# A change to a kernel

A Trainium2 kernel in raw Bass. Each change is traced through the code before it is run; then its result is given, and at the end why.

## The inputs

From the reference program:

~~~python
D_MODEL = 1024
BATCH = 1
SEQ = 512
DEPTH = 1
GRID_W = 64
CTX_LEN = 256
HY_WIDTH = 512
ML_HEADS = 4
ML_DK = 64
ML_DV = 128
ML_WIDTH = ML_HEADS * ML_DV
MIX_WIDTH = HY_WIDTH + ML_WIDTH
HY_COLS = 3 * HY_WIDTH
QK_COLS = ML_HEADS * ML_DK
N_GATES = 4 * ML_HEADS
ML_COLS = 2 * QK_COLS + 2 * ML_WIDTH + N_GATES
IN_COLS = HY_COLS + ML_COLS
SHORT_W = 3
FILTER_EMB = 33
FILTER_HIDDEN = 64
DECAY_TARGET = 1e-2
FAST_DECAY_PCT = 0.3
SLOW_DECAY_PCT = 1.5
CHUNK = 128
GATE_CAP = 15.0
N_EXPERTS = 16
EXPERT_FF = 2048
CAP_FACTOR = 2
EPS = 1e-6
kernel_name = 'hyena_mlstm_ec_moe_diffusion_block'
_drawn_inputs = setup_inputs
def setup_inputs(seed: int = 0) -> dict:
    key = jax.random.key(seed)
    ks = iter(jax.random.split(key, 40))
    def nrm(shape, scale):
        return scale * jax.random.normal(next(ks), shape, jnp.float32)
    D, E, F, H = D_MODEL, N_EXPERTS, EXPERT_FF, ML_HEADS
    f_bias = jnp.linspace(3.0, 6.0, H, dtype=jnp.float32)[None, :]
    ml_gate_b = jnp.concatenate([nrm((DEPTH, H), 0.1), f_bias + nrm((DEPTH, H), 0.1),
                                 nrm((DEPTH, H), 0.1), f_bias + nrm((DEPTH, H), 0.1)], axis=-1)
    return {
        'x': nrm((BATCH, SEQ, D), 1.0),
        'c': nrm((BATCH, D), 1.0),
        'ctx': nrm((BATCH, CTX_LEN, D), 1.0),
        'c_ctx': nrm((D,), 1.0),
        'w_mod': nrm((DEPTH, D, 6 * D), D ** -0.5),
        'b_mod': nrm((DEPTH, 6 * D), 0.01),
        'pre_norm1': 1.0 + nrm((DEPTH, D), 0.05),
        'post_norm1': 1.0 + nrm((DEPTH, D), 0.05),
        'pre_norm2': 1.0 + nrm((DEPTH, D), 0.05),
        'post_norm2': 1.0 + nrm((DEPTH, D), 0.05),
        'w_in': nrm((DEPTH, D, IN_COLS), D ** -0.5),
        'conv_w': nrm((DEPTH, SHORT_W, HY_COLS), SHORT_W ** -0.5),
        'conv_b': nrm((DEPTH, HY_COLS), 0.01),
        'filt_w1': nrm((DEPTH, FILTER_EMB, FILTER_HIDDEN), FILTER_EMB ** -0.5),
        'filt_b1': nrm((DEPTH, FILTER_HIDDEN), 0.1),
        'filt_w2': nrm((DEPTH, FILTER_HIDDEN, FILTER_HIDDEN), FILTER_HIDDEN ** -0.5),
        'filt_b2': nrm((DEPTH, FILTER_HIDDEN), 0.1),
        'filt_w3': nrm((DEPTH, FILTER_HIDDEN, FILTER_HIDDEN), FILTER_HIDDEN ** -0.5),
        'filt_b3': nrm((DEPTH, FILTER_HIDDEN), 0.1),
        'filt_w4': nrm((DEPTH, FILTER_HIDDEN, 2 * HY_WIDTH), 0.02),
        'filt_freq': 1.0 + nrm((DEPTH, FILTER_HIDDEN), 0.05),
        'hyena_bias': nrm((DEPTH, HY_WIDTH), 0.5),
        'ml_gate_b': ml_gate_b,
        'ml_norm': 1.0 + nrm((DEPTH, ML_WIDTH), 0.05),
        'w_out': nrm((DEPTH, MIX_WIDTH, D), MIX_WIDTH ** -0.5),
        'w_router': nrm((DEPTH, D, E), D ** -0.5),
        'w_exp_gate': nrm((DEPTH, E, D, F), D ** -0.5),
        'w_exp_up': nrm((DEPTH, E, D, F), D ** -0.5),
        'w_exp_down': nrm((DEPTH, E, F, D), F ** -0.5),
    }
def setup_inputs(seed=0):
    import zlib
    import numpy as np
    out = dict(_drawn_inputs(seed))
    spreads = {}
    factors = {'post_norm2': 2.71}
    for name, (base, spread) in spreads.items():
        noise = np.random.default_rng([zlib.crc32(name.encode()), seed]).standard_normal(out[name].shape)
        drawn = base * np.exp(spread * noise) if base else spread * noise
        out[name] = jnp.asarray(drawn.astype(out[name].dtype))
    for name, factor in factors.items():
        out[name] = (out[name] * factor).astype(out[name].dtype)
    return out
~~~

## The kernel

This version passes the check below. Parts that the changes do not touch are left out, as marked.

~~~python
import math
from contextlib import ExitStack
import numpy as np
import concourse.bass as bass
from concourse import mybir
F32 = mybir.dt.float32
ALU = mybir.AluOpType
ACT = mybir.ActivationFunctionType
AX = mybir.AxisListType
D, L, LC = 1024, 512, 256
P = 128
KD = D // P
NLT, NCT = L // P, LC // P
NTT = NLT + NCT
HY, DK, DV, NH = 512, 64, 128, 4
# ... lines 16 to 24 left out
CH = 512
# ... lines 26 to 84 left out
def block_kernel(nc, A, out):
    ctx = ExitStack()
    with ctx:
# ... lines 88 to 203 left out
        OWN_HOME = {6: moe[:, 1024:5120], 23: yacc[:, :], 9: fr[:, 3072:7168]}
# ... lines 205 to 231 left out
        d_x, d_pos, d_ctx, d_row, d_gate, d_wr = map(sem, ["d_x", "d_pos", "d_ctx", "d_row", "d_gate", "d_wr"])
# ... lines 233 to 248 left out
        S = {n: sem(n) for n in names}
        SLOT_OF = [3, 7, 6, 5, 0, 1, 4, 2]
        NPAIR = E // 2
        TILES = []
# ... lines 253 to 256 left out
        NTI = len(TILES)
        LAST = [t for t in TILES if t[0] != "d"] + [t for t in TILES if t[0] == "d"]
# ... lines 259 to 269 left out
        racc = slot(6, 0, 2048)
        def done_count(kind, i):
            return DONE.index((kind, i)) + 1
        w_mod, w_in, w_out = A["w_mod"][0], A["w_in"][0], A["w_out"][0]
        N_VEC1, N_VEC2 = 8, 7
        hy_bank, qk_bank, kc_bank, v_bank, usp_bank = {}, {}, {}, {}, {}
        ksp_bank, htl_bank, htc_bank = {}, {}, {}
        TAPS = [(1, 0), (1, 2), (0, 0), (0, 2), (0, 1), (0, 3), (1, 1), (1, 3)]
        def mb_bank(h, d):
            return (4, 4, 2, 5)[h] + d
        SCORE_BANK = [2, 3, 1, 4]
        def head_tile(n):
            p, r = divmod(n, 2 * NLT)
            return 2 * p + r % 2, r // 2
        INV_BANK = [0, 1, 0, 1]
        O_BANK = [6, 7, 0, 0]
        PART_BANK = [5, 5, 5, 6]
        usq = moe[:, 3072:3584].rearrange("p (c n) -> p c n", n=DV)
        def folded(c, w):
            if c < 2:
                return usp[:, w, (c + w) % 2, :]
            return ksp[:, w, c - 2, 0, :]
        block = ctx.enter_context(nc.Block())
        @block.sync
        def _(sp):
            def rows(dst, r, src, n):
                sp.dma_start(dst[r:r + n, :], src.rearrange("(a b) -> a b", b=P)).then_inc(d_vec2, 16)
            sp.dma_start(cst[:, :], A["cst"]).then_inc(d_cst, 16)
            sp.dma_start(dlb, A["dl"]).then_inc(d_cst, 16)
            sp.wait_ge(S["g_ms"], 1)
            sp.dma_start(vr2[R_CW:R_CW + 36, :],
                         A["conv_w"][0].rearrange("w (a b) -> (w a) b", b=P)).then_inc(d_vec2, 16)
            rows(vr2, R_CB, A["conv_b"][0], 12)
            rows(vr2, R_MLN, A["ml_norm"][0], 4)
            for half in range(2):
                sp.dma_start(fw3[FH * half:FH * (half + 1), :], A["filt_w3"][0]).then_inc(d_fw, 16)
            for half in range(2):
                sp.dma_start(fw4[FH * half:FH * (half + 1), :], A["filt_w4"][0]).then_inc(d_taps, 16)
            sp.dma_start(hyb[0:1, :], A["hyena_bias"]).then_inc(d_taps, 16)
            sp.dma_start(slot(5, 0, 2048), A["dft"]).then_inc(d_dft, 16)
            def weight(n):
                kind, i, at = LOADS[n]
                before = [t[0:2] for t in LOADS[:n] if t[2] == at]
                if before:
                    sp.wait_ge(S["p_w"], done_count(*before[-1]))
                dst = slot(at)
                if kind == "m":
                    r, kp = divmod(i, 4)
                    src = w_mod[kp * 2 * P:(kp + 1) * 2 * P, r * 2048:(r + 1) * 2048]
                    dst = dst.rearrange("p (k n) -> p k n", k=2)
                elif kind == "i":
                    src, dst = w_in[:, i * CH:(i + 1) * CH], dst.rearrange("p (k n) -> p k n", k=KD)
                else:
                    src, dst = w_out[:, i * CH:(i + 1) * CH], dst.rearrange("p (k n) -> p k n", k=KD)
                sp.dma_start(dst, src.rearrange("(k p) n -> p k n", p=P)).then_inc(d_w[at], 16)
            ROWS_BEHIND = {("i", 0): (0, 1), ("i", 1): (2, 3, 4, 5, 6, 7), ("i", 2): (8, 9, 10, 11, 12),
                           ("i", 3): (13, 14), ("i", 4): (15,)}
            def row_part(h):
                if h == 2:
                    sp.wait_ge(S["p_htl"], KD)
                if h >= 3:
                    sp.wait_ge(S["v_mod"], h - 2)
                r, k = divmod(h, KD)
                sp.dma_start(ROW_HOME[h % 3], w_mod[k * P:(k + 1) * P, (r + 1) * 2048:(r + 2) * 2048])\
                    .then_inc(d_home[h % 3], 16)
            def expert_tile(i, pair, order=TILES):
                kind, st = order[i]
                e2, q = divmod(st, 4)
                first = isinstance(pair, int) and pair == 0
                r = ring_turn(i, first) % NSLOT
                dst, loaded = slot(SLOT_OF[r]), d_ring[r]
                if first and i in OWN_HOME:
                    dst, loaded = OWN_HOME[i], d_home[list(OWN_HOME).index(i)]
                ex = 2 * pair + e2
                if kind == "d":
                    src = A["w_exp_down"][0, bass.ds(ex, 1), q * CH:(q + 1) * CH, :]
                    src = src.rearrange("o (p k) n -> p (o k) n", p=P)
                    dst = dst.rearrange("p (k n) -> p k n", k=4)
                else:
                    w = A["w_exp_gate" if kind == "g" else "w_exp_up"]
# ... lines 350 to 355 stand in the diff
                if kind == "d":
                    sp.wait_ge(S["p_dn"], 8 * pair + st + 1)
                else:
                    sp.wait_ge(S["p_gu"], 16 * pair + 2 * st + (1 if kind == "g" else 2))
            for n in range(len(LOADS)):
                if n == 2:
                    sp.dma_start(cx, A["ctx"][0].rearrange("(c p) n -> p c n", p=P)).then_inc(d_ctx, 16)
                    sp.dma_start(x3, A["x"][0].rearrange("(c p) n -> p c n", p=P)).then_inc(d_x, 16)
                    sp.dma_start(xn, A["pos"].rearrange("(c p) n -> p c n", p=P)).then_inc(d_pos, 16)
                if n == 4:
                    sp.dma_start(wgate_sb, w_in[:, 6 * CH:6 * CH + 16].rearrange("(k p) n -> p k n", p=P))\
                        .then_inc(d_gate, 16)
                    sp.dma_start(gb, A["ml_gate_b"][0].partition_broadcast(P)).then_inc(d_gate, 16)
                if LOADS[n][0:2] == ("o", 1):
                    sp.wait_ge(S["p_inv"], NCH)
                    expert_tile(1, 0)
                weight(n)
                for h in ROWS_BEHIND.get(LOADS[n][0:2], ()):
                    row_part(h)
                if LOADS[n][0:2] == ("i", 4):
                    sp.wait_ge(S["v_mod"], NROW)
                    sp.dma_start(idft_home, A["idft"]).then_inc(d_inv, 16)
            sp.wait_ge(S["p_w"], done_count("i", 5))
            expert_tile(0, 0)
            sp.wait_ge(S["p_num"], 16)
            expert_tile(2, 0)
            expert_tile(3, 0)
            sp.wait_ge(S["v_grow"], 2)
            sp.dma_start(wr.rearrange("p (a b) e -> p a (b e)", b=2), A["w_router"][0].rearrange("(a p b) e -> p a (b e)", p=P, b=2)).then_inc(d_wr, 16)
            expert_tile(9, 0)
            sp.wait_ge(S["p_num"], NH * NLT)
            sp.wait_ge(S["v_hn"], NLT)
            expert_tile(6, 0)
            sp.wait_ge(S["p_w"], len(DONE))
            expert_tile(4, 0)
            expert_tile(5, 0)
            expert_tile(7, 0)
            sp.wait_ge(S["p_lg"], NLT)
            sp.wait_ge(S["p_g1"], 5)
            expert_tile(8, 0)
            expert_tile(23, 0)
            in_ring = [i for i in range(NTI) if i not in OWN_HOME]
            for n, i in enumerate(in_ring):
                used(i, 0)
                if n + NSLOT < len(in_ring):
                    expert_tile(in_ring[n + NSLOT], 0)
                else:
                    expert_tile(n + NSLOT - len(in_ring), 1)
            with sp.Fori(1, NPAIR - 1) as j:
                for i in range(NTI):
                    used(i, j)
                    expert_tile((i + NSLOT) % NTI, j if i + NSLOT < NTI else j + 1)
            for i in range(NTI - NSLOT):
                used(i, NPAIR - 1, LAST)
                expert_tile(i + NSLOT, NPAIR - 1, LAST)
            for c in range(NLT - 1):
                sp.wait_ge(S["v_res"], c + 1)
                sp.dma_start(out[0, c * P:(c + 1) * P, :], y3[:, c, :]).then_inc(d_out, 16)
            for half in range(2):
                h = slice(half * CH, (half + 1) * CH)
                sp.wait_ge(S["v_res"], NLT + half)
                sp.dma_start(out[0, (NLT - 1) * P:L, h], y3[:, NLT - 1, h]).then_inc(d_out, 16)
            sp.wait_ge(d_out, 16 * (NLT + 1))
        @block.gpsimd
        def _(pool):
            g = nc.gpsimd
            g.memset(vr2, 0.0).then_inc(S["g_ms"], 1)
            g.memset(brow, 0.0).then_inc(S["g_zero"], 1)
            g.memset(prow, 0.0).then_inc(S["g_zero"], 1)
            g.memset(moe[:, 5632:5888], 0.0).then_inc(S["g_zero"], 1)
            g.memset(epsc, EPS).then_inc(S["g_zero"], 1)
            for r, n, src in ((R_C, 8, A["c"][0]), (R_CC, 8, A["c_ctx"]), (R_PRE1, 8, A["pre_norm1"][0]),
                              (R_PRE2, 8, A["pre_norm2"][0]), (R_BMOD, 48, A["b_mod"][0])):
                pool.dma_start(vr1[r:r + n, :], src.rearrange("(a b) -> a b", b=P)).then_inc(d_vec1, 16)
            for n, src in enumerate((A["pre_norm2"][0], A["b_mod"][0, 3 * D:4 * D], A["b_mod"][0, 4 * D:5 * D])):
                pool.dma_start(vr3[4 * n:4 * n + 4, :], src.rearrange("(a b) -> a b", b=2 * P)).then_inc(d_vec1, 16)
            pool.wait_ge(S["g_zero"], 2)
            for i, (o, norm) in enumerate(((2 * D, "post_norm1"), (5 * D, "post_norm2"))):
                r = 64 * i
                pool.dma_start(brow[r:r + 33:32, :], A["b_mod"][0, o:o + D].rearrange("(a n) -> a n", a=2)).then_inc(d_row, 16)
# ... lines 436 to 469 left out
        def _(pe):
# ... lines 471 to 789 left out
            def numerators(n):
# ... lines 791 to 794 left out
                for i, h in enumerate(heads):
                    po = DK * (h % 2)
                    own = slice((h // 2) * (DV + 1), (h // 2 + 1) * (DV + 1))
                    carried = cstate[po:po + DK, :, :, :].rearrange("p d s n -> p (d s) n")
                    mm(B[5 + 2 * i][:, 0:2 * (DV + 1)].rearrange("p (d n) -> p d n", d=2),
                       qt[po:po + DK, h // 2, c * P:(c + 1) * P], carried[:, c:8 - c:7 - 2 * c, own], start=True, stop=True)
# ... lines 801 to 936 left out
                for k in range(4):
                    for c in range(NLT):
                        dk = 4 * g + k
                        x = mm(B[6 + g][:, k * P:(k + 1) * P], x3[:, c, pair_rows(dk)], psel[:, c, :],
                               start=(c == 0), stop=(c == NLT - 1))
                x.then_inc(S["p_xs"], 1)
            def gather_quarter(q, ks=(0, 1)):
                for k in ks:
                    for c in range(NLT):
                        if q == 0 and k == 0:
                            pe.wait_ge(S["v_slot"], 3 + c)
                        x = mm(B[FIRST_BANK[q]][:, k * P:(k + 1) * P], x3[:, c, pair_rows(2 * q + k)], psel[:, c, :],
                               start=(c == 0), stop=(c == NLT - 1))
                if ks[-1] == 1:
                    x.then_inc(S["p_xs"], 1)
            def expert_pair(jm, first, last):
                def ring_tile(kind, st):
                    i = (LAST if last else TILES).index((kind, st))
                    if first and i in OWN_HOME:
                        n = list(OWN_HOME).index(i)
                        pe.wait_ge(d_home[n], 16 * (len(range(n, NROW, 3)) + 1))
                        return OWN_HOME[i]
                    n, r = divmod(ring_turn(i, first), NSLOT)
                    count = NTI // NSLOT * jm + NTI // NSLOT + n + 1
                    pe.wait_ge(d_ring[r], 16 * count)
                    return slot(SLOT_OF[r])
                def weights_turned():
                    pe.wait_ge(S["g_sel"], 2 * jm + 4)
                    for c in range(NLT):
                        x = tr(B[4][:, c * P:(c + 1) * P], pw[:, c, :], idn)
                    x.then_inc(S["p_pwt"], 1)
                def gate_up(e2):
                    for q in range(4):
                        if last and e2 == 1 and q == 1:
                            pe.wait_ge(S["v_yacc"], 8 * jm + 8)
                            weights_turned()
                        if last and e2 == 1 and q in (2, 3):
                            accumulator(q - 2)
                        wg = ring_tile("g", 4 * e2 + q).rearrange("p (k n) -> p k n", k=2)
                        if e2 == 0 and first:
                            if q == 0:
                                gather_quarter(0)
                                gather_quarter(1, (0,))
                            elif q < 3:
                                gather_quarter(q + 1)
                            pe.wait_ge(S["a_xs" if q % 2 else "v_xs"], 2 * (q // 2) + 2)
                        if e2 == 0 and q == 0 and not first:
                            pe.wait_ge(S["v_xs"], 4 * jm + 8)
                        if e2 == 0 and q == 2 and not first:
                            pe.wait_ge(S["a_xs"], 4 * jm + 8)
                        def products(w, up):
                            for k in range(2):
                                for n in range(4):
                                    if last and e2 == 1 and (q, k, n, up) == (0, 0, 2, 1):
                                        pe.wait_ge(S["a_hdt"], 2 * jm + 4)
                                    rows = slice(CAP, P) if n % 2 else slice(0, CAP)
                                    x = mm(B[2 * up + n // 2][rows, :], xst[:, 2 * q + k, CAP * e2:CAP * (e2 + 1)],
                                           w[:, k, n * CH:(n + 1) * CH],
                                           start=(q == 0 and k == 0), stop=(q == 3 and k == 1))
                            x.then_inc(S["p_gu"], 1)
                        products(wg, 0)
                        if e2 == 0 and first and q == 0:
                            gather_quarter(1, (1,))
                        products(ring_tile("u", 4 * e2 + q).rearrange("p (k n) -> p k n", k=2), 1)
                def turn(e2, m):
                    pe.wait_ge(S["v_hid"], 4 * jm + 4 + 2 * e2 + m + 1)
                    b = 3 if m else 4
                    for k in range(4):
                        x = tr(B[b][:, k * P:(k + 1) * P], hid[:, m, k:CH:4], idn)
                    x.then_inc(S["p_ht"], 1)
                def down(e2):
                    turned = S["v_hdt" if e2 else "a_hdt"]
                    src = hdl if last and e2 else hdt
                    own = last and e2 == 1
                    bank = LAST_DOWN if own else 5
                    for q in range(4):
                        if q % 2 == 0:
                            pe.wait_ge(turned, 2 * jm + 2 + q // 2 + 1)
                        if q == 0 and not (first and e2 == 0) and not own:
                            pe.wait_ge(S["a_ye"], 4 * jm + 4 + 2 * e2)
# ... lines 1017 to 1022 stand in the diff
                                       wd[:, k, half * CH:(half + 1) * CH],
                                       start=(q == 0 and k == 0), stop=(q == 3 and k == 3))
                        x.then_inc(S["p_dn"], 1)
                        if last and e2 == 0 and q == 0:
                            pe.wait_ge(S["a_pwt"], jm + 2)
                            turn(1, 0)
                        if last and e2 == 0 and q == 1:
                            turn(1, 1)
                            accumulator(2)
                        if last and e2 == 0 and q == 2:
# ... lines 1033 to 1039 stand in the diff
                gate_up(0)
                if first:
                    turn(0, 0)
                else:
                    scatter(jm, range(0, 6))
                    turn(0, 0)
                    scatter(jm, range(6, 8))
                turn(0, 1)
                if last:
                    gate_up(1)
                    down(0)
                    down(1)
                    return
                down(0)
                gate_up(1)
                weights_turned()
                pe.wait_ge(S["v_sel"], 4 * jm + 12)
                if not first:
                    pe.wait_ge(S["v_yacc"], 8 * jm + 8)
                gather_half(jm, 1)
                pe.wait_ge(S["a_pwt"], jm + 2)
                turn(1, 0)
                gather_half(jm, 0)
                turn(1, 1)
                down(1)
            def accumulator(n):
                c, half = divmod(n, 2)
                mm(B[SCATTER_BANK[n]][:, :], idn, y3[:, c, half * CH:(half + 1) * CH], start=True, stop=False)
            def scatter(jm, ns):
                for n in ns:
                    c, half = divmod(n, 2)
                    if n == 0:
                        pe.wait_ge(S["a_pwt"], jm + 1)
                        pe.wait_ge(S["a_ye"], 4 * jm + 4)
                    if n >= 2:
                        pe.wait_ge(S["v_yacc"], 8 * jm + n - 1)
                    mm(B[6 + half][:, :], pwt[:, c, :], ye[:, half * CH:(half + 1) * CH],
                       start=True, stop=True).then_inc(S["p_sca"], 1)
            expert_pair(-1, True, False)
            with pe.Fori(0, NPAIR - 2) as jm:
                expert_pair(jm, False, False)
            expert_pair(NPAIR - 2, False, True)
            pe.wait_ge(S["a_ye"], 4 * NPAIR - 1)
            for n in range(2 * NLT):
                c, half = divmod(n, 2)
                if n == 1:
                    pe.wait_ge(S["v_ye"], 1)
                if n == 4:
                    accumulator(7)
                mm(B[SCATTER_BANK[n]][:, :], pwt[:, c, :], ye[:, half * CH:(half + 1) * CH],
                   start=False, stop=True).then_inc(S["p_sca"], 1)
        @block.scalar
        def _(act):
            a = nc.scalar
            act.dma_start(zft[0:FEMB, :], A["zft"]).then_inc(d_filt, 16)
            act.dma_start(fw1[0:FEMB, :], A["filt_w1"][0]).then_inc(d_filt, 16)
            act.wait_ge(S["g_ms"], 1)
            for n, name in enumerate(("filt_b1", "filt_b2", "filt_b3", "filt_freq")):
                act.dma_start(vr2[R_FB + n:R_FB + n + 1, :].rearrange("p (h n) -> p h n", h=2),
                              A[name].unsqueeze(1).broadcast_to([1, 2, FH])).then_inc(d_vec2, 16)
            for half in range(2):
                act.dma_start(fw2[FH * half:FH * (half + 1), :], A["filt_w2"][0]).then_inc(d_fw, 16)
            done = [0]
            def link(ins):
                done[0] += 1
                ins.then_inc(S["a_ch"], 1)
                act.wait_ge(S["a_ch"], done[0])
            act.wait_ge(d_cst, 32)
            for c in range(NLT):
                a.activation(dcy[:, c, :], dlb, ACT.Exp, scale=cst[:, C_TC + c:C_TC + c + 1]).then_inc(S["a_dec"], 1)
            for n in range(3):
                act.wait_ge(S["v_arg"], n + 1)
                a.activation(fh, fa, ACT.Sin, scale=TURN).then_inc(S["a_fil"], 1)
            act.wait_ge(S["v_vt"], 2)
            a.activation(mcur[:, 0:16], v1t[:, R_C:R_C + 16], ACT.Tanh, scale=0.5).then_inc(S["a_th"], 1)
            def odd_part(n, p_done, dst, banks, used):
                act.wait_ge(p_done, 2 * n + 1)
                a.activation(dst, B[banks[n][0]][:, :], ACT.Copy).then_inc(used, 1)
            def filter_odd(n):
                odd_part(n, S["p_ksp"], ksp[:, n % 2, n // 2, 1, :], ksp_bank, S["a_ksp"])
            def squares(t):
# ... lines 1121 to 1153 left out
            for m in range(4):
                act.wait_ge(S["p_qk"], m + 1)
                dst = (qt if m < 2 else kt)[:, m % 2, :]
                a.activation(dst, B[qk_bank[m]][:, :], ACT.Copy, scale=DK ** -0.5 if m < 2 else 1.0)\
# ... lines 1158 to 1279 left out
            def expert_pair(j, last):
# ... lines 1281 to 1287 left out
                def results(e2):
                    act.wait_ge(S["p_dn"], 8 * j + 4 * e2 + 4)
                    own = last and e2 == 1
                    for half in range(1 if own else 2):
                        a.activation(ye[CAP * e2:CAP * (e2 + 1), half * CH:(half + 1) * CH],
                                     B[LAST_DOWN if own else 5][CAP * half:CAP * (half + 1), :], ACT.Copy).then_inc(S["a_ye"], 1)
# ... lines 1294 to 1330 left out
        def _(dve):
# ... lines 1332 to 1394 left out
            for t in range(NTT):
                src = cx[:, t, :] if t < NCT else x3[:, t - NCT, :]
                dst = cx[:, t, :] if t < NCT else xn[:, t - NCT, :]
                v.tensor_scalar(dst, src, rst[:, t:t + 1], None, ALU.mult).then_inc(S["v_xn"], 1)
# ... lines 1399 to 1421 left out
            def turned(b, i0, w):
# ... lines 1423 to 1428 left out
            for w in range(2):
                link(v.tensor_tensor(two(aff1[:, w, 0, :]), turned(1, 2, w), two(v1t[:, R_BMOD + 8:R_BMOD + 16]), ALU.add))
                link(stt(aff1[:, w, 0, :], aff1[:, w, 0, :], 1.0, v1t[:, R_PRE1:R_PRE1 + 8], ALU.add, ALU.mult))
                x = v.tensor_tensor(two(aff1[:, w, 1, :]), turned(1, 0, w), two(v1t[:, R_BMOD:R_BMOD + 8]), ALU.add)
# ... lines 1433 to 1445 left out
            def conv(n):
# ... lines 1447 to 1452 left out
                dst = (x0t[:, m, :], ut[:, m, :], ctmp[:, m % 2, :])[i]
                w = [v2t[:, R_CW + 12 * s + n:R_CW + 12 * s + n + 1] for s in range(3)]
                link(v.tensor_scalar(dst, src[:, :], w[1], v2t[:, R_CB + n:R_CB + n + 1], ALU.mult, ALU.add))
                link(stt(dst[:, 1:L], src[:, 0:L - 1], w[0], dst[:, 1:L], ALU.mult, ALU.add))
                x = stt(dst[:, 0:L - 1], src[:, 1:L], w[2], dst[:, 0:L - 1], ALU.mult, ALU.add)
                if i < 2:
                    x.then_inc(S["v_conv"], 1)
                else:
                    link(x)
                    v.tensor_tensor(ut[:, m, :], ut[:, m, :], dst, ALU.mult).then_inc(S["v_conv"], 1)
# ... lines 1463 to 1497 left out
            for n in range(7):
                s = 1 << n
                src, dst = atp[:, n % 2, :], atp[:, 1 - n % 2, :]
                link(v.tensor_tensor(dst[0:32, 64:192], src[0:32, 64:192], src[0:32, 64 - s:192 - s], ALU.max))
                link(v.tensor_tensor(dst[32:64, 64:192], src[32:64, 64:192], src[32:64, 64 + s:192 + s], ALU.max))
# ... lines 1503 to 1545 left out
            v.tensor_tensor(two(aff2[:, 1, :]), turned(0, 2, 0), two(v1t[:, R_BMOD + 24:R_BMOD + 32]),
# ... lines 1547 to 1689 left out
            link(v.tensor_tensor(two(aff2[:, 0, :]), turned(6, 0, 0), two(v1t[:, R_BMOD + 32:R_BMOD + 40]), ALU.add))
# ... lines 1691 to 1695 left out
            for c in range(NLT):
# ... lines 1697 to 1712 left out
                if c == 0:
                    dve.wait_ge(d_wr, 16)
# ... lines 1715 to 1779 left out
            def scattered(jm, n):
                c, half = divmod(n, 2)
                dve.wait_ge(S["p_sca"], 8 * jm + n + 1)
                dst = y3[:, c, half * CH:(half + 1) * CH]
                v.tensor_tensor(dst, dst, B[6 + half][:, :], ALU.add).then_inc(S["v_yacc"], 1)
            def expert_pair(jm, first, last):
                def hidden(e2, m):
                    if m == 0:
                        dve.wait_ge(S["p_gu"], 16 * jm + 16 + 8 * e2 + 8)
                    dve.wait_ge(S["a_sil"], 4 * jm + 4 + 2 * e2 + m + 1)
                    v.tensor_tensor(hid[:, m, :], sil[:, m, :], B[2 + m][:, :], ALU.mult).then_inc(S["v_hid"], 1)
                def turned_hidden(m):
                    dve.wait_ge(S["p_ht"], 4 * jm + 4 + 2 + m + 1)
                    v.tensor_copy((hdl if last else hdt)[:, m, :], B[3 if m else 4][:, :]).then_inc(S["v_hdt"], 1)
                hidden(0, 0)
                if not first:
                    scattered(jm, 0)
                hidden(0, 1)
                if not first:
                    for n in range(1, 2 * NLT):
                        scattered(jm, n)
                if not last:
                    dve.wait_ge(S["g_sel"], 2 * jm + 4)
                    selection(jm + 2)
# ... lines 1804 to 1807 left out
                if not last:
                    gathered(jm + 2)
# ... lines 1810 to 1824 left out
            with dve.Fori(0, NPAIR - 2) as jm:
                expert_pair(jm, False, False)
# ... lines 1827 to 1862 left out
~~~

## The check

Each version is built for the chip and then run in the instruction-level simulator with its race detector on. The run must end, and the outputs must be finite and agree with the reference within bounds. A version can fail by a data race, a semaphore race, a deadlock, NaN or inf, wrong values, a read of memory that it has not written, or a refusal by the build. The simulator fills memory that was never written with NaN and refuses most reads of bytes that still belong to an earlier tile.

## Change 1, to the kernel above

~~~diff
--- before.py
+++ after.py
@@ -350,6 +350,10 @@
                     src = w[0, bass.ds(ex, 1), q * 2 * P:(q + 1) * 2 * P, :]
                     src = src.rearrange("o (p k) n -> p (o k) n", p=P)
                     dst = dst.rearrange("p (k n) -> p k n", k=2)
+                if order is LAST and i == NTI - 1:
+                    sp.dma_start(dst[:, 0:2, :], src[:, 0:2, :]).then_inc(loaded, 16)
+                    sp.dma_start(dst[:, 2:4, :], src[:, 2:4, :]).then_inc(d_wr, 16)
+                    return
                 sp.dma_start(dst, src).then_inc(loaded, 16)
             def used(i, pair, order=TILES):
                 kind, st = order[i]
@@ -1017,6 +1021,8 @@
                         wd = ring_tile("d", 4 * e2 + q).rearrange("p (k n) -> p k n", k=4)
                         at = CAP if q % 2 else 0
                         for k in range(4):
+                            if own and q == 3 and k == 2:
+                                pe.wait_ge(d_wr, 32)
                             for half in range(2):
                                 x = mm(B[bank][CAP * half:CAP * (half + 1), :],
                                        src[:, q // 2, k * P + at:k * P + at + CAP],
@@ -1033,7 +1039,8 @@
                             accumulator(3)
                         if own and q == 0:
                             accumulator(4)
-                        if own and q == 2:
+                        if own and q == 1:
+                            pe.wait_ge(turned, 2 * jm + 4)
                             accumulator(5)
                             pe.wait_ge(S["a_ye"], 4 * jm + 6)
                             accumulator(6)
~~~

### Trace

1. Hunks in order.
 - `expert_tile`: for `order is LAST and i == NTI - 1`, one DMA becomes two. `dst[:, 0:2, :]` increments `loaded`, and `dst[:, 2:4, :]` increments `d_wr`.
 - `down`: a new `pe.wait_ge(d_wr, 32)` before k = 2 of q = 3 when `own`.
 - `down`, after `p_dn`: the block with `accumulator(5)`, the `a_ye` wait and `accumulator(6)` moves from q = 2 to q = 1, behind a new wait `turned >= 2*jm + 4`. It touches the `SCATTER_BANK[5]` and `[6]` banks.

2. Which tile is split? `SLOT_OF` has 8 entries, and the tiles are 8 g, 8 u and 8 d, so NTI = 24 (consistent with indices up to 23 and `NTI // NSLOT` turns). `LAST` puts the d tiles last, so index 23 should be ("d", 7), giving e2 = 1, q = 3. The list's own fill is left out. The calls `expert_tile(i + NSLOT, NPAIR - 1, LAST)` run i = 0..15, so index 23 is issued exactly once. Calls in the Fori use the default `TILES`; `LAST` is a new list object, so `is` is false there. No looped DMA increments `d_wr`.

3. Are the slices legal? For kind d, `dst` is "p (k n) -> p k n" with k = 4, and `src` is [128, 4, 1024] with `ex` = 15. Both halves are [128, 2, 1024] on each side, and dim 0 still walks 128 partitions. Together they cover k = 0..3 with no overlap. Both stand behind the same `used(15, ...)` wait on SP, so the write after read on the slot is held for the second half too. This closes.

4. Does PE read only landed bytes? `ring_tile("d", 7)` waits `d_ring[r] >= 16*count`; the first half still supplies the one increment of 16 that this count expects. It covers `wd[:, 0]` and `wd[:, 1]`. At k = 2, before either `half`, PE waits `d_wr >= 32`; `wd[:, 2]` and `wd[:, 3]` follow in program order. The total on `d_wr` is 16 from `wr` plus 16 here, so 32 requires both to complete in full.

5. Can two DMAs sharing `d_wr` fill each other's waits? The Trainium skill's DMA page warns that engine increments of two DMAs in flight can pass a wait early. The first wait is DVE's `dve.wait_ge(d_wr, 16)` at c = 0 of the router work. SP passes `sp.wait_ge(S["p_lg"], NLT)` before tile 8, and the tail DMA is far later. The logits need the router weights DVE prepares behind that wait, although the exact lines are left out. Independently, expert gathers need a selection derived from the logits, and SP's late `used` waits need `p_gu` from those gathers. The two transfers are therefore not in flight together, and 16 can only come from the first.

6. Does the d_wr wait hang? SP issues both halves back to back after `used(15)`, which awaits `p_gu`, the last g/u tile. For i = 0..15 in `LAST` no `p_dn` is awaited. All `p_gu` come in `gate_up(1)`, before `down(0)` and `down(1)`. No cycle.

7. Moved block at q = 1, jm = NPAIR - 2 = 6. `turned` is `v_hdt` for e2 = 1. Its q = 0 wait is 2·6+2+0+1 = 15; the q = 2 wait is 16; the new wait is 2·6+4 = 16. The second `turned_hidden(1)` gives 16 after `p_ht`, and both `turn(1, 0)` and `turn(1, 1)` were issued in `down(0)`. DVE therefore needs nothing from q = 2.

8. Is bank 3 free for `accumulator(5)`? `turned_hidden(1)` reads `B[3]` and increments `v_hdt`; if `SCATTER_BANK[5]` is 3 or 4, wait 16 covers its read exactly as the q = 2 wait did before. The definition is left out. Any other bank would have to depend on something PE learns between q = 1 and q = 2, and the only wait there is that same 16 plus tile loads, which guard SBUF.

9. `accumulator(6)`: `a_ye >= 4·6+6 = 30` stays in front. `results(0)` for j = 7 waits `p_dn >= 60`, met by `down(0)`; its two copies take `a_ye` from 28 to 30 and drain `B[5]`. `results(1)` awaits 64, later on ACT's queue. Nothing printed waits for the `p_dn` of `down(1)` q = 2 alone, so waiting one tile earlier closes no loop. ACT's middle lines are left out.

10. Are the data final? Both accumulators read `y3`, and `gate_up(1)` q = 1 waited `v_yacc >= 56`, the end of the previous pair's adds. Their banks must differ from `LAST_DOWN`, which already was being accumulated at the old q = 2 point and is still open at q = 3; moving inside the group changes no overlap. The later scatter uses `start=False`, and no new `start=True` falls between.

11. Weighing: no fault is met. The riskiest access is PE's read of `wd[:, 2:4]`, closed by `pe.wait_ge(d_wr, 32)`; next is the early write of `accumulator(5)`, closed by `pe.wait_ge(turned, 2 * jm + 4)`. The residue is the unseen `SCATTER_BANK` and ACT order. The forecast is a pass.

Verdict before the run: it passes the check (chance of passing: 90 in 100).

### Result

The version passed the check. It also gave the right result on a Trainium2 chip.

## Why change 1 passed

A near version failed with a data race:

~~~text
PsumBankConflict: PSUM bank conflict (core 0): PE WRITE(B3) and the earlier DVE READ(B3) both use PSUM bank 3, partitions 0-31, and nothing orders them: the earlier instruction is DVE instruction #575 and engine PE is only synchronized with DVE instructions through #574.
Prior Instruction I-3950 : DVE TensorCopy wait:S[p_ht]>=32 out=[dt.float32@moe_set+512:[[6144, 128], [1, 512]]] in=[dt.float32@B3_set:[[512, 128], [1, 512]]]  update:S[v_hdt]++1
[cut]
~~~

From that version to this one:

~~~diff
--- before.py
+++ after.py
@@ -1040,6 +1040,7 @@
                         if own and q == 0:
                             accumulator(4)
+                        if own and q == 1:
+                            pe.wait_ge(turned, 2 * jm + 4)
                             accumulator(5)
-                        if own and q == 1:
                             pe.wait_ge(S["a_ye"], 4 * jm + 6)
                             accumulator(6)
~~~

The riskiest spot is `accumulator(5)`, now issued one tile earlier. It writes a PSUM bank that DVE may still be reading in `turned_hidden(1)`, which copies `B[3]` to `hdl`.

The message names that read. `wait:S[p_ht]>=32` is `4 * jm + 4 + 2 + m + 1` with jm = 6 and m = 1, and the copy raises `v_hdt` to 16. In the near version `accumulator(5)` stood under `q == 0`, where PE had waited only for 15, the m = 0 copy. DVE #574 is therefore likely that copy and #575 the m = 1 copy. Since `accumulator(5)` is the only PSUM write whose place differs, `SCATTER_BANK[5]` is 3 by inference.

Here `pe.wait_ge(turned, 2 * jm + 4)` demands 16 before the write. Both `turn` calls were issued in `down(0)`, so the wait does not depend on later PE work.

The PSUM skill page supplies the deciding rule: two engines must not access one bank and quadrant at once, so the semaphore guard goes by bank. The message shows the checker applying it.

The split load is held separately: its second half increments `d_wr`, and `pe.wait_ge(d_wr, 32)` precedes k = 2.

The trace in hindsight. The forecast was right. Steps 7 and 8 decided it: they find the wait at 16 and link it to the read of `B[3]`.

Step 6 is false in "All `p_gu` come in `gate_up(1)`": each pair gives 16, 8 from `gate_up(0)` and 8 from `gate_up(1)`. Its conclusion stands, because `used(15)` needs the last one, which still precedes both `down` calls.

Steps 2, 5, 8, 9 and 10 rested partly on left-out lines: the fill of `TILES`, the router, `SCATTER_BANK`, ACT's middle lines and `LAST_DOWN`. The near run settles bank 3 for `accumulator(5)` by inference. The pass, in the simulator and on the chip, shows no fault in these runs from the shared `d_wr` or the earlier `accumulator(6)`.

To carry over. When a PSUM write is moved earlier on PE, find the last read of that bank by another engine and check that PE's waits cover that read, not only the read before it.
